# One layer with parallel attention and mLSTM mixers, then gated FFN

A Trainium2 kernel in raw Bass, and a series of changes to it. Each change is traced through the code, then its result is given.

The kernel streams weight chunks of `CH` = 2048 columns by DMA into three `w_raw` slots; ACT rounds each into `w_hi` and DVE (GPSIMD for the first half of chunk 0) forms the remainder `w_lo`, both in a ring of six slots. PE multiplies these with the split activations `hT_hi` and `hT_lo` and accumulates in the four banks of `pp`, while `pa` takes gates, scores and output products. Blocks 0 to 3 leave features on the partitions, blocks 4 to 6 leave tokens there, and blocks 7 to 10 hold the gates. ACT and DVE read the banks for the convolution, softmax, mLSTM weighting, merge and FFN. Counting semaphores such as `chunk_used`, `lo_ready`, `conv_step` and `proj_free` order the engines, with each wait naming the count that its predecessor must have reached.

## The inputs

The reference program's inputs, by name, type and shape:

~~~text
x: float32 [1, 256, 1024]
mix_norm_g: float32 [1, 1024]
w_in: float32 [1, 1024, 5640]
conv_qk: float32 [1, 4, 1024]
b_igate: float32 [1, 4]
b_fgate: float32 [1, 4]
mlstm_norm_g: float32 [1, 512]
w_out_attn: float32 [1, 512, 1024]
w_out_mlstm: float32 [1, 512, 1024]
w_o: float32 [1, 1024, 1024]
ffn_norm_g: float32 [1, 1024]
w_ffn_gate: float32 [1, 1024, 2816]
w_ffn_up: float32 [1, 1024, 2816]
w_ffn_down: float32 [1, 2816, 1024]
final_norm_g: float32 [1024]
~~~

## The kernel

This version passes the check below. Parts that the changes do not touch are left out, as marked.

~~~python
from contextlib import ExitStack
import concourse.bass as bass
from concourse import mybir
ALU = mybir.AluOpType
ACT = mybir.ActivationFunctionType
F32 = mybir.dt.float32
F32R = mybir.dt.float32r
BF16 = mybir.dt.bfloat16
P = 128
S = 256
T = S // P
D = 1024
KT = D // P
H_A, D_A = 8, 64
H_M, D_M = 4, 128
W_A, W_M = H_A * D_A, H_M * D_M
CONV = 4
F = 2816
EPS = 1e-6
MASKED = -1e30
LOWEST = -3.0e38
Q_A, K_A, V_A = 0, W_A, 2 * W_A
Q_M = 3 * W_A
K_M, V_M, O_M = Q_M + W_M, Q_M + 2 * W_M, Q_M + 3 * W_M
I_M = Q_M + 4 * W_M
G_A = I_M + 2 * H_M
G_M = G_A + D
CH = 2048
RAW = 3
RING = 6
BLOCKS = [Q_M, K_M, Q_A, K_A, V_A, V_M, O_M, G_A, G_A + 512, G_M, G_M + 512]
FEATURE_MAJOR = 4
GATES = 7
NB = len(BLOCKS)
C_OUT = 2 * NB
C_WO = C_OUT + 4
C_FFN = C_WO + 4
FG = F // 256
FIRST = 0
HALVES = (slice(0, D // 2), slice(D // 2, D))
WARM = 32
AHEAD = 4
def slot_of(c):
    return c % RING
def build(nc, x, mix_norm_g, w_in, conv_qk, b_igate, b_fgate, mlstm_norm_g, w_out_attn,
# ... lines 46 to 55 left out
    with ExitStack() as ctx:
        def sb(name, shape, dt=F32):
            return ctx.enter_context(nc.sbuf_tensor(name, shape, dt))
        def sem(name):
            return ctx.enter_context(nc.semaphore(name))
# ... lines 61 to 120 left out
        pp = ctx.enter_context(nc.psum_tensor("pp", [P, 4, 512], F32))
        pa = ctx.enter_context(nc.psum_tensor("pa", [P, 4, 512], F32))
# ... lines 123 to 145 left out
        normed = sem("normed")
        squares_warm = sem("squares_warm")
        first_half_loaded = sem("first_half_loaded")
        first_half_hi = sem("first_half_hi")
        first_half_lo = sem("first_half_lo")
        vec_turned = sem("vec_turned")
        vcol_set = sem("vcol_set")
        turned = sem("turned")
        hT_hi_set = sem("hT_hi_set")
        hT_lo_set = sem("hT_lo_set")
        wif_hi_set = sem("wif_hi_set")
        wif_lo_set = sem("wif_lo_set")
        wif_padded = sem("wif_padded")
        tile0_done = sem("tile0_done")
        proj_free = [sem(f"proj_free{s}") for s in range(2)]
        tap3_done = sem("tap3_done")
        conv_step = sem("conv_step")
        silu_done = sem("silu_done")
        gates_done = sem("gates_done")
        gate_rows_set = sem("gate_rows_set")
        log_done = sem("log_done")
        exp1_done = sem("exp1_done")
        scans_done = sem("scans_done")
        exp_m_done = sem("exp_m_done")
        cols_turned = sem("cols_turned")
        m_spread = sem("m_spread")
        rcol_set = sem("rcol_set")
        w_exp_done = sem("w_exp_done")
        w_masked = sem("w_masked")
        qk_m_done = sem("qk_m_done")
        w_ready = sem("w_ready")
        v_ml_set = sem("v_ml_set")
        scores_done = sem("scores_done")
        scores_read = sem("scores_read")
        nsmax_set = sem("nsmax_set")
        exp_done = sem("exp_done")
        prob_ready = sem("prob_ready")
# ... lines 183 to 229 left out
        def as_source(ap, src):
            return ap.rearrange("p (k n) -> p k n", n=src.shape[-1])
        @block.sync
        def _(sp):
            def load(c, src):
                if c >= RAW:
                    sp.wait_ge(lo_ready, c - RAW + 1)
                if c == RAW:
                    sp.wait_ge(first_half_lo, 1)
                if c == 0:
                    sp.dma_start(as_source(w_raw[:, 0, 0:CH // 2], src), src[:, 0:4]).then_inc(first_half_loaded, 16)
                    sp.dma_start(as_source(w_raw[:, 0, CH // 2:CH], src), src[:, 4:8]).then_inc(chunk_loaded[0], 16)
                else:
                    sp.dma_start(as_source(w_raw[:, c % RAW, :], src), src).then_inc(chunk_loaded[c % RAW], 16)
# ... lines 244 to 284 left out
        def _(pool):
            steps = [0]
            def link(ins):
                steps[0] += 1
                ins.then_inc(pool_step, 1)
                pool.wait_ge(pool_step, steps[0])
            def rsqrt(n):
                pool.wait_ge(sumsq_done, 2 * n + 1)
                link(nc.gpsimd.tensor_scalar(meansq[:, n:n + 1], sumsq[:, 2 * n:2 * n + 1], EPS, None, ALU.add))
                pool.wait_ge(sumsq_done, 2 * n + 2)
                link(nc.gpsimd.tensor_tensor(meansq[:, n:n + 1], meansq[:, n:n + 1],
                                             sumsq[:, 2 * n + 1:2 * n + 2], ALU.add))
                nc.gpsimd.tensor_tensor(rstd[:, n:n + 1], meansq[:, n:n + 1], minus_half[:, 0:1],
                                        ALU.pow).then_inc(rstd_done, 1)
# ... lines 299 to 306 left out
            nc.gpsimd.tensor_tensor(w_lo[:, 0, 0:CH // 2], w_raw[:, 0, 0:CH // 2],
                                    w_hi[:, 0, 0:CH // 2].bitcast(F32), ALU.subtract).then_inc(first_half_lo, 1)
            nc.gpsimd.memset(row_one, 1.0).then_inc(ones_set, 1)
            link(nc.gpsimd.memset(sel, 0.0))
# ... lines 311 to 343 left out
        def _(act):
            def split_hi(c):
                act.wait_ge(chunk_loaded[c % RAW], 16 * (c // RAW + 1))
                if c >= RING:
                    act.wait_ge(chunk_used, c - RING + 1)
                nc.scalar.activation(w_hi[:, slot_of(c), :], w_raw[:, c % RAW, :], ACT.Copy).then_inc(hi_ready, 1)
            def square(n, h, wait, value):
                act.wait_ge(wait, value)
                if n:
                    act.wait_ge(sumsq_done, 2 * n + h - 1)
                half = slice(512 * h, 512 * (h + 1))
                nc.scalar.activation(o_sb[:, half], x_t[:, n % 2, half], ACT.Square, scale=D ** -0.5,
                                     accum_out=sumsq[:, 2 * n + h:2 * n + h + 1]).then_inc(sumsq_done, 1)
            def turn_hi(e, t, banks, which=(0, 1)):
                for b in which:
                    act.wait_ge(turned, 2 * e + b + 1)
                    nc.scalar.activation(hT_hi[:, 4 * b:4 * b + 4, t * P:(t + 1) * P],
                                         banks[b].rearrange("p (k n) -> p k n", k=4), ACT.Copy).then_inc(hT_hi_set, 1)
            def tap3(c):
                b, h = divmod(c, 2)
                act.wait_ge(chunk_used, c + 1)
                if c == 0:
                    act.wait_ge(vcol_set, 1)
                for f in range(2):
                    ft = 4 * b + 2 * h + f
                    col = 4 + 3 * 8 + ft
                    ins = nc.scalar.activation(qk_m[:, ft, :], pp[:, 2 * (b % 2) + h, f * S:(f + 1) * S],
                                               ACT.Copy, scale=vcol[:, col:col + 1])
                ins.then_inc(tap3_done, 1)
            def copy_qk(c):
                b, h = divmod(c, 2)
                act.wait_ge(chunk_used, c + 1)
                ft = 4 * (b - 2) + 2 * h
                nc.scalar.activation(qk_a[:, ft:ft + 2, :],
                                     pp[:, 2 * (b % 2) + h, :].rearrange("p (f n) -> p f n", f=2),
                                     ACT.Copy).then_inc(proj_free[b % 2], 1)
            def read_gate(c):
                b, h = divmod(c, 2)
                act.wait_ge(chunk_used, c + 1)
                n = 2 * ((b - GATES) % 2) + h
                nc.scalar.activation((region_a, region_b)[(b - GATES) // 2][:, 512 * n:512 * (n + 1)],
                                     pp[:, 2 * (b % 2) + h, :], ACT.Sigmoid).then_inc(proj_free[b % 2], 1)
            def merged_hi(j):
                act.wait_ge(merged, j + 1)
                nc.scalar.activation(hT_hi[:, 2 * j:2 * j + 2, :], qk_m[:, 2 * j:2 * j + 2, :], ACT.Copy
                                     ).then_inc(m_hi_set, 1)
            def read_block(b, dst, func):
                for t in range(T):
                    if t == 0:
                        act.wait_ge(tile0_done, b - FEATURE_MAJOR + 1)
                    else:
                        act.wait_ge(chunk_used, 2 * b + 2)
                    nc.scalar.activation(dst(t), pp[:, 2 * (b % 2) + t, :], func).then_inc(proj_free[b % 2], 1)
            def softmax_exp(p):
                act.wait_ge(nsmax_set, p + 1)
                for e in range(2):
                    for lo, hi, q in ((0, 128, 0), (128, 384, 1)):
                        n = 4 * p + 2 * e + q
                        part = prob[:, p % 2, e, lo:hi]
                        ins = nc.scalar.activation(part, part, ACT.Exp, bias=nsmax[:, n:n + 1],
                                                   scale=D_A ** -0.5, accum_out=ssum[:, n:n + 1])
                ins.then_inc(exp_done, 1)
            def copy_pT(p):
                act.wait_ge(prob_turned, p + 1)
                if p:
                    act.wait_ge(pv_done, p)
                else:
                    act.wait_ge(m_spread, 1)
                for e in range(2):
                    ins = nc.scalar.activation(pT[:, e, :], pa[:, 2 + e, 0:384], ACT.Copy)
                ins.then_inc(pT_set, 1)
            def ya_hi(p):
                act.wait_ge(pv_done, p + 1)
                nc.scalar.activation(yT_hi[:, p, :], pa[:, 0, 0:S], ACT.Copy).then_inc(ya_hi_set, 1)
            act.wait_ge(squares_warm, 1)
            nc.scalar.activation(sinv[:, 0:8], minus_half[:, :], ACT.Square)
# ... lines 420 to 423 left out
            act.wait_ge(first_half_loaded, 16)
            nc.scalar.activation(w_hi[:, 0, 0:CH // 2], w_raw[:, 0, 0:CH // 2], ACT.Copy).then_inc(first_half_hi, 1)
            turn_hi(0, 0, (pa[:, 0, :], pa[:, 1, :]), (1,))
            turn_hi(1, 1, (pp[:, 2, :], pp[:, 3, :]))
            act.wait_ge(chunk_loaded[0], 16)
            nc.scalar.activation(w_hi[:, 0, CH // 2:CH], w_raw[:, 0, CH // 2:CH], ACT.Copy).then_inc(hi_ready, 1)
            for c in range(1, AHEAD):
                split_hi(c)
                if c == 2:
                    act.wait_ge(wif_padded, 2)
                    nc.scalar.activation(wif[:, :, 0:36], wif_pad, ACT.Copy).then_inc(wif_hi_set, 1)
                    nc.scalar.activation(wif[:, :, 36:64], wif_pad[:, :, 4:32], ACT.Copy).then_inc(wif_hi_set, 1)
            for c in range(C_OUT):
                if c == 1:
                    act.wait_ge(sel_set, 1)
                    nc.scalar.activation(sel_r, sel, ACT.Copy).then_inc(sel_r_set, 1)
                    nc.scalar.activation(m_rows, sel[:, 0:S], ACT.Copy, scale=0.0).then_inc(sel_r_set, 1)
                if c == 2:
                    act.wait_ge(gate_rows_set, 1)
# ... lines 443 to 445 left out
                if c == 3:
                    act.wait_ge(scans_done, 1)
                    nc.scalar.activation(m_rows[0:H_M, :], row_m, ACT.Copy).then_inc(mrow_hi_set, 1)
                    nc.scalar.activation(row_e, row_e, ACT.Exp, scale=-1.0).then_inc(exp_m_done, 1)
                if c in (4, 5):
# ... lines 451 to 530 left out
            def hidden(i, g):
                def two(ap):
                    return ap[:, g % 2, :].rearrange("p (f n) -> p f n", f=2)
                act.wait_ge(chunk_used, i * 6 + (C_FFN + 3 * g))
                if i is not FIRST:
                    act.wait_ge(a_lo_set, i * 2 + (g - 1))
                nc.scalar.activation(two(hid), pa[:, 0:2, S:2 * S], ACT.Copy).then_inc(gate_rest, 1)
                act.wait_ge(chunk_used, i * 6 + (C_FFN + 3 * g + 1))
                nc.scalar.activation(two(up_sum), pa[:, 2:4, S:2 * S], ACT.Copy).then_inc(up_rest, 1)
                act.wait_ge(gate_summed, i * 2 + g)
                nc.scalar.activation(hid[:, g % 2, :], hid[:, g % 2, :], ACT.Silu).then_inc(silu_f_done, 1)
                act.wait_ge(prod_done, i * 2 + g + 1)
                if i is not FIRST:
                    act.wait_ge(chunk_used, i * 6 + (C_FFN + 3 * g - 1))
                nc.scalar.activation(yT_hi[:, 2 * (g % 2):2 * (g % 2) + 2, :],
                                     hid[:, g % 2, :].rearrange("p (f n) -> p f n", f=2), ACT.Copy
                                     ).then_inc(a_hi_set, 1)
            hidden(FIRST, 1)
            with act.Fori(1, (FG - 1) // 2) as i:
                for j in range(2):
                    c = C_FFN + 2 + 3 * j
                    for r in range(3):
                        act.wait_ge(chunk_loaded[(c + r) % RAW], i * 32 + 16 * ((c + r) // RAW + 1))
                        act.wait_ge(chunk_used, i * 6 + (c + r - RING + 1))
                        nc.scalar.activation(w_hi[:, slot_of(c + r), :], w_raw[:, (c + r) % RAW, :], ACT.Copy
                                             ).then_inc(hi_ready, 1)
# ... lines 557 to 571 left out
            act.wait_ge(out11_ready, 1)
            act.dma_start(out_d[:, 1, HALVES[1]], rb_t[:, 1, HALVES[1]]).then_inc(stored, 16)
        @block.vector
        def _(dve):
            steps = [0]
            def link(ins):
                steps[0] += 1
                ins.then_inc(dve_step, 1)
                dve.wait_ge(dve_step, steps[0])
            def split_lo(c):
                dve.wait_ge(hi_ready, c + 1)
                nc.vector.tensor_tensor(w_lo[:, slot_of(c), :], w_raw[:, c % RAW, :],
                                        w_hi[:, slot_of(c), :].bitcast(F32), ALU.subtract).then_inc(lo_ready, 1)
            def turn_lo(e, t, banks):
                for b, bank in enumerate(banks):
                    dve.wait_ge(hT_hi_set, 2 * e + b + 1)
                    part = (slice(None), slice(4 * b, 4 * b + 4), slice(t * P, (t + 1) * P))
                    nc.vector.tensor_tensor(hT_lo[part], bank.rearrange("p (k n) -> p k n", k=4),
                                            hT_hi[part].bitcast(F32), ALU.subtract).then_inc(hT_lo_set, 1)
            def conv(c):
                b, h = divmod(c, 2)
                dve.wait_ge(tap3_done, c + 1)
                for s in range(1, CONV):
                    for f in range(2):
                        ft = 4 * b + 2 * h + f
                        col = 4 + (CONV - 1 - s) * 8 + ft
                        n = 6 * c + 2 * (s - 1) + f
                        if s > 1:
                            dve.wait_ge(conv_step, n - 1)
                        ins = nc.vector.scalar_tensor_tensor(
                            out=qk_m[:, ft, s:S], in0=pp[:, 2 * (b % 2) + h, f * S:(f + 1) * S - s],
                            scalar=vcol[:, col:col + 1], in1=qk_m[:, ft, s:S], op0=ALU.mult, op1=ALU.add)
                        ins.then_inc(conv_step, 1)
            def score_w(h):
                dve.wait_ge(qk_m_done, h + 1)
                if h == 0:
                    dve.wait_ge(w_masked, 2)
                nc.vector.scalar_tensor_tensor(out=wm[:, h, :], in0=pa[:, h % 2, 0:384], scalar=D_M ** -0.5,
                                               in1=wm[:, h, :], op0=ALU.mult, op1=ALU.mult).then_inc(w_ready, 1)
            def score_max(p):
                dve.wait_ge(alibi_set, 2)
                if p >= 2:
                    dve.wait_ge(prob_turned, p - 1)
                for e in range(2):
                    dve.wait_ge(scores_done, 2 * p + e + 1)
                    for lo, hi, q in ((0, 128, 0), (128, 384, 1)):
                        n = 4 * p + 2 * e + q
                        ins = nc.vector.tensor_tensor_reduce(
                            out=prob[:, p % 2, e, lo:hi], in0=pa[:, 2 + e, lo:hi],
                            in1=alibi[:, 2 * p + e, lo:hi], scale=1.0, scalar=LOWEST, op0=ALU.add,
                            op1=ALU.max, accum_out=smax[:, n:n + 1])
                    ins.then_inc(scores_read, 1)
# ... lines 624 to 626 left out
            def prob_scale(p):
                dve.wait_ge(exp_done, p + 1)
                link(nc.vector.reciprocal(sinv[:, 4 * p:4 * p + 4], ssum[:, 4 * p:4 * p + 4]))
                for e in range(2):
                    for lo, hi, q in ((0, 128, 0), (128, 384, 1)):
                        n = 4 * p + 2 * e + q
                        part = prob[:, p % 2, e, lo:hi]
                        ins = nc.vector.tensor_scalar(part, part, sinv[:, n:n + 1], None, ALU.mult)
                ins.then_inc(prob_ready, 1)
            def ya_lo(p):
                dve.wait_ge(ya_hi_set, p + 1)
                nc.vector.tensor_tensor(yT_lo[:, p, :], pa[:, 0, 0:S], yT_hi[:, p, :].bitcast(F32),
                                        ALU.subtract).then_inc(ya_lo_set, 1)
            def head_out(h):
                dve.wait_ge(num_done, h + 1)
                if h == 0:
                    dve.wait_ge(proj_free[0], 6)
                both = pa[:, 1, 0:2 * (D_M + 1)].rearrange("p (t n) -> p t n", t=T)
                link(nc.vector.scalar_tensor_tensor(
# ... lines 646 to 663 left out
            def merge_attention(n):
                if n == 0:
                    dve.wait_ge(proj_free[0], 10)
                    dve.wait_ge(proj_free[1], 8)
                dve.wait_ge(chunk_used, C_OUT + 2 * n + 1)
                part = region_a[:, 1024 * n:1024 * (n + 1)]
                nc.vector.tensor_tensor(part, (pa, pp)[n][:, 0:2, :].rearrange("p b n -> p (b n)"), part, ALU.mult)
            def merge_mlstm(n):
                dve.wait_ge(chunk_used, C_OUT + 2 * n + 2)
                for b in range(2):
                    part = slice(512 * (2 * n + b), 512 * (2 * n + b + 1))
                    link(nc.vector.tensor_tensor(region_b[:, part], (pa, pp)[n][:, 2 + b, :], region_b[:, part],
                                                 ALU.mult))
                    nc.vector.tensor_tensor(region_a[:, part], region_a[:, part], region_b[:, part], ALU.add
                                            ).then_inc(merged, 1)
            def merged_lo(j):
                dve.wait_ge(m_hi_set, j + 1)
                nc.vector.tensor_tensor(hT_lo[:, 2 * j:2 * j + 2, :], qk_m[:, 2 * j:2 * j + 2, :],
                                        hT_hi[:, 2 * j:2 * j + 2, :].bitcast(F32), ALU.subtract
                                        ).then_inc(m_lo_set, 1)
            def residual(t, n, bank, done, value, ready):
                half = slice(512 * n, 512 * (n + 1))
                dve.wait_ge(done, value)
                nc.vector.tensor_tensor(x_t[:, t, half], bank, x_t[:, t, half], ALU.add).then_inc(ready, 1)
            def norm(n, gain):
                t = n % 2
                dve.wait_ge(rstd_done, n + 1)
                for h in range(2):
                    half = slice(512 * h, 512 * (h + 1))
                    nc.vector.scalar_tensor_tensor(out=rb_t[:, t, half], in0=x_t[:, t, half],
                                                   scalar=rstd[:, n:n + 1], in1=gain[:, half],
                                                   op0=ALU.mult, op1=ALU.mult).then_inc(normed, 1)
# ... lines 696 to 701 left out
            nc.vector.tensor_tensor(w_lo[:, 0, CH // 2:CH], w_raw[:, 0, CH // 2:CH],
                                    w_hi[:, 0, CH // 2:CH].bitcast(F32), ALU.subtract).then_inc(lo_ready, 1)
            dve.wait_ge(vec_turned, 1)
            nc.vector.tensor_copy(vcol[:, :], pp[:, 1, 0:36]).then_inc(vcol_set, 1)
# ... lines 706 to 716 left out
            for c in range(C_OUT):
                if c == 2:
                    dve.wait_ge(gates_done, 1)
                    dve.wait_ge(bif_loaded, 32)
                    nc.vector.tensor_scalar(row_i, pa[0:H_M, 0, 0:S], b_if[:, 0:1], None, ALU.add)
                    link(nc.vector.tensor_scalar(row_f, pa[32:32 + H_M, 0, 0:S], b_if[:, 1:2], None, ALU.add))
                    nc.vector.tensor_tensor(row_i, pa[64:64 + H_M, 0, 0:S], row_i, ALU.add)
                    link(nc.vector.tensor_tensor(row_f, pa[96:96 + H_M, 0, 0:S], row_f, ALU.add))
                    nc.vector.scalar_tensor_tensor(out=row_l, in0=row_f, scalar=-1.0, in1=row_f, op0=ALU.mult,
                                                   op1=ALU.min).then_inc(gate_rows_set, 1)
                    dve.wait_ge(log_done, 1)
                    dve.wait_ge(ones_set, 1)
                    link(nc.vector.scalar_tensor_tensor(out=row_f, in0=row_f, scalar=0.0, in1=row_l,
                                                        op0=ALU.min, op1=ALU.subtract))
                    link(nc.vector.tensor_tensor_scan(row_b, row_one, row_f, 0.0, ALU.mult, ALU.add))
                    link(nc.vector.tensor_tensor(row_i, row_i, row_b, ALU.subtract))
                    link(nc.vector.tensor_tensor_scan(row_m, row_one, row_i, 0.0, ALU.mult, ALU.max))
                    nc.vector.tensor_tensor(row_e, row_b, row_m, ALU.add).then_inc(scans_done, 1)
                    dve.wait_ge(mrow_hi_set, 1)
                    dve.wait_ge(sel_r_set, 2)
                    nc.vector.tensor_tensor(m_rows[32:32 + H_M, :], row_m, m_rows[0:H_M, :].bitcast(F32),
                                            ALU.subtract).then_inc(mrow_lo_set, 1)
                if c == 4:
                    dve.wait_ge(cols_turned, 1)
                    nc.vector.tensor_copy(rcol[:, :], pa[:, 1, 0:16]).then_inc(rcol_set, 1)
                if c in (6, 8):
                    score_w(c - 6)
                    score_w(c - 5)
                if c == 10:
                    score_max(0)
                if c == 11:
                    prob_scale(0)
                    score_max(1)
                if c == 12:
                    prob_scale(1)
                    dve.wait_ge(cols_turned, 1)
                    dve.wait_ge(m_spread, 1)
                    nc.vector.memset(vm[:, :, :, D_M:D_M + 1], 1.0).then_inc(v_ml_set, 1)
                    for t in range(T):
                        if t == 0:
                            dve.wait_ge(tile0_done, 2)
                        else:
                            dve.wait_ge(chunk_used, 2 * 5 + 2)
                        nc.vector.tensor_copy(vm[:, t, :, 0:D_M],
                                              pp[:, 2 + t, :].rearrange("p (h n) -> p h n", h=H_M)
                                              ).then_inc(proj_free[1], 1)
                if c == 13:
                    ya_lo(0)
# ... lines 765 to 775 left out
                    head_out(1)
                if c == 18:
                    ya_lo(3)
                    head_out(2)
                if c == 19:
                    head_out(3)
                    dve.wait_ge(lnr_set, 1)
                    dve.wait_ge(var_set, H_M)
                    for h in range(H_M):
                        for t in range(T):
                            part = o_t[:, t, h * D_M:(h + 1) * D_M]
                            n = 2 * h + t
                            ins = nc.vector.tensor_scalar(part, part, mv[:, n, 0:1], lnr[:, n:n + 1],
                                                          ALU.subtract, ALU.mult)
                    ins.then_inc(y_normed, 1)
                split_lo(c + AHEAD)
                if c < 4:
                    conv(c)
                if c == 21:
                    for b in range(2):
                        dve.wait_ge(ym_hi_set, b + 1)
                        for f in range(2):
                            h = 2 * b + f
                            ins = nc.vector.scalar_tensor_tensor(
                                out=yT_lo[:, 4 + h, :], in0=pa[:, 2 + b, f * S:(f + 1) * S],
                                scalar=vcol[:, h:h + 1], in1=yT_hi[:, 4 + h, :].bitcast(F32),
                                op0=ALU.mult, op1=ALU.subtract)
                        ins.then_inc(ym_lo_set, 1)
            split_lo(C_WO)
            split_lo(C_WO + 1)
            merge_attention(0)
            split_lo(C_WO + 2)
            merge_mlstm(0)
            merged_lo(0)
            merged_lo(1)
            split_lo(C_WO + 3)
            merge_attention(1)
# ... lines 813 to 831 left out
            dve.wait_ge(silu_f_done, 1)
            dve.wait_ge(chunk_used, C_FFN + 2)
            first = hid[:, 0, :].rearrange("p (t n) -> p t n", t=T)
            nc.vector.tensor_tensor(first, pa[:, 2:4, 256:512], first, ALU.mult).then_inc(prod_done, 1)
# ... lines 836 to 840 left out
            def hidden(i, g):
                def two(ap):
                    return ap[:, g % 2, :].rearrange("p (f n) -> p f n", f=2)
                dve.wait_ge(gate_rest, i * 2 + g)
                nc.vector.tensor_tensor(two(hid), pa[:, 0:2, 0:S], two(hid), ALU.add).then_inc(gate_summed, 1)
                dve.wait_ge(up_rest, i * 2 + g)
                nc.vector.tensor_tensor(two(up_sum), pa[:, 2:4, 0:S], two(up_sum), ALU.add).then_inc(up_summed, 1)
                dve.wait_ge(silu_f_done, i * 2 + g + 1)
                dve.wait_ge(up_summed, i * 2 + g)
# ... lines 850 to 853 left out
                nc.vector.tensor_tensor(yT_lo[part], hid[:, g % 2, :].rearrange("p (f n) -> p f n", f=2),
                                        yT_hi[part].bitcast(F32), ALU.subtract).then_inc(a_lo_set, 1)
            hidden(FIRST, 1)
            with dve.Fori(1, (FG - 1) // 2) as i:
                for j in range(2):
                    c = C_FFN + 2 + 3 * j
                    for r in range(3):
                        dve.wait_ge(hi_ready, i * 6 + (c + r + 1))
                        nc.vector.tensor_tensor(w_lo[:, slot_of(c + r), :], w_raw[:, (c + r) % RAW, :],
                                                w_hi[:, slot_of(c + r), :].bitcast(F32), ALU.subtract
                                                ).then_inc(lo_ready, 1)
                    hidden(i, j)
            split_lo(C_FFN + 2 + 3 * (FG - 1))
# ... lines 867 to 870 left out
            def out_gain(t, half):
                nc.vector.tensor_tensor(rb_t[:, t, half], x_t[:, t, half], gain_fin[:, half], ALU.mult
                                        ).then_inc(gained, 1)
            def out_norm(t, half, ready):
                dve.wait_ge(rstd_done, 5 + t)
                nc.vector.scalar_tensor_tensor(out=rb_t[:, t, half], in0=x_t[:, t, half],
                                               scalar=rstd[:, 4 + t:5 + t], in1=gain_fin[:, half],
                                               op0=ALU.mult, op1=ALU.mult).then_inc(ready, 1)
# ... lines 879 to 887 left out
        def _(pe):
            mm = nc.tensor.matmul
            def feature_chunk(c, bank):
                s = slot_of(c)
                hi, lo = w_hi[:, s, :], w_lo[:, s, :]
                for f in range(2):
                    o = bank[:, f * S:(f + 1) * S]
                    for k in range(KT):
                        w = slice(k * 256 + f * P, k * 256 + (f + 1) * P)
                        mm(o, hi[:, w], hT_hi[:, k, :], start=(k == 0), stop=False)
                        mm(o, hi[:, w], hT_lo[:, k, :], start=False, stop=False)
                        ins = mm(o, lo[:, w], hT_hi[:, k, :], start=False, stop=(k == KT - 1))
                return ins
            def split_chunk(c, banks):
                s = slot_of(c)
                for f in range(2):
                    w = [slice(k * 256 + f * P, k * 256 + (f + 1) * P) for k in range(KT)]
                    for k in range(KT):
                        mm(banks[:, f, :], w_hi[:, s, w[k]], hT[:, k], start=(k == 0), stop=False)
                    for k in range(KT):
                        ins = mm(banks[:, f, 0:S], w_lo[:, s, w[k]], hT_hi[:, k, :], start=False,
                                 stop=(k == KT - 1))
                return ins
            def token_product(o, aT_hi, aT_lo, k, t, w, s, start, stop):
                tok = slice(t * P, (t + 1) * P)
                mm(o, aT_hi[:, k, tok], w_hi[:, s, w], start=start, stop=False)
                mm(o, aT_lo[:, k, tok], w_hi[:, s, w], start=False, stop=False)
                return mm(o, aT_hi[:, k, tok], w_lo[:, s, w], start=False, stop=stop)
            def turn(src, banks, halves=None):
                for b, bank in enumerate(banks):
                    if halves is not None:
                        pe.wait_ge(normed, halves + b + 1)
                    for k in range(4):
                        n = 4 * b + k
                        ins = nc.tensor.transpose(bank[:, k * P:(k + 1) * P], src[:, n * P:(n + 1) * P], ident[:, :])
                    ins.then_inc(turned, 1)
# ... lines 924 to 930 left out
            def gates():
                pe.wait_ge(wif_hi_set, 2)
                pe.wait_ge(wif_lo_set, 1)
                for k in range(KT):
                    mm(pa[0:100, 0, 0:S], wif[:, k, :], hT_hi[:, k, :], start=(k == 0), stop=False)
                    ins = mm(pa[0:100, 0, 0:S], wif[:, k, :], hT_lo[:, k, :], start=False, stop=(k == KT - 1))
                ins.then_inc(gates_done, 1)
# ... lines 938 to 951 left out
            def mlstm_scores(h):
                if h == 0:
                    pe.wait_ge(silu_done, 4)
                    pe.wait_ge(rcol_set, 1)
                if h >= 2:
                    pe.wait_ge(w_ready, h - 1)
                q, k = qk_m[:, h, :], qk_m[:, H_M + h, :]
                mm(pa[:, h % 2, 0:S], k[:, 0:P], q, start=True, stop=True)
                mm(pa[:, h % 2, S:384], k[:, P:S], q[:, P:S], start=True, stop=True).then_inc(qk_m_done, 1)
            def scores(p):
# ... lines 962 to 969 left out
                for e in range(2):
                    half = slice(e * D_A, (e + 1) * D_A)
                    q, k = qk_a[half, p, :], qk_a[half, 4 + p, :]
                    mm(pa[:, 2 + e, 0:P], q[:, 0:P], k[:, 0:P], start=True, stop=True)
                    mm(pa[:, 2 + e, P:384], q[:, P:S], k, start=True, stop=True).then_inc(scores_done, 1)
            def prob_turn(p):
                pe.wait_ge(prob_ready, p + 1)
                pe.wait_ge(scores_read, min(2 * p + 4, H_A))
                if p == 3:
                    pe.wait_ge(pT_set, 3)
                for e in range(2):
                    for n in range(3):
                        ins = nc.tensor.transpose(pa[:, 2 + e, n * P:(n + 1) * P],
                                                  prob[:, p % 2, e, n * P:(n + 1) * P], ident[:, :])
                ins.then_inc(prob_turned, 1)
            def pv(p):
# ... lines 986 to 988 left out
                else:
                    pe.wait_ge(w_ready, H_M)
                    pe.wait_ge(proj_free[0], 4)
                for e in range(2):
                    half = slice(e * D_A, (e + 1) * D_A)
# ... lines 994 to 997 left out
            def numerators(h):
                if h == 0:
                    pe.wait_ge(w_ready, H_M)
                    pe.wait_ge(v_ml_set, 1)
                    pe.wait_ge(proj_free[1], 4)
                else:
                    pe.wait_ge(num_read, h)
                n = D_M + 1
                mm(pa[:, 1, 0:n], wm[:, h, 0:P], vm[:, 0, h, :], start=True, stop=True)
                mm(pa[:, 1, n:2 * n], wm[:, h, P:S], vm[:, 0, h, :], start=True, stop=False)
                mm(pa[:, 1, n:2 * n], wm[:, h, S:384], vm[:, 1, h, :], start=False, stop=True).then_inc(num_done, 1)
            def ym_turn():
                pe.wait_ge(y_normed, 1)
# ... lines 1011 to 1018 left out
            for c in range(C_OUT):
                b, h = divmod(c, 2)
                if c:
                    pe.wait_ge(lo_ready, c + 1)
                if c == 0:
                    hh, hl, lh = (w_hi, hT_hi), (w_hi, hT_lo), (w_lo, hT_hi)
                    order = ((hh, 0), (hl, 0), (hh, 1), (hl, 1), (lh, 1), (lh, 0))
                    for f in range(2):
                        for n, ((w_part, x_part), half) in enumerate(order):
                            pe.wait_ge(((first_half_hi, hi_ready) if w_part is w_hi else
                                        (first_half_lo, lo_ready))[half], 1)
                            pe.wait_ge(hT_hi_set if x_part is hT_hi else hT_lo_set, 3 + half)
                            for k in range(4 * half, 4 * half + 4):
                                ins = mm(pp[:, 0, f * S:(f + 1) * S],
                                         w_part[:, 0, k * 256 + f * P:k * 256 + (f + 1) * P], x_part[:, k, :],
                                         start=(n == 0 and k == 0), stop=(n == 5 and k == 3))
                    ins.then_inc(chunk_used, 1)
                elif b < FEATURE_MAJOR or b >= GATES:
                    if b >= GATES:
                        pe.wait_ge(proj_free[b % 2], 2 * (b // 2 - 1) - 1 + h)
                    elif b >= 2:
                        pe.wait_ge(conv_step, 6 * (c - 3))
                    if c == 1:
                        pe.wait_ge(vcol_set, 1)
                    feature_chunk(c, pp[:, 2 * (b % 2) + h, :]).then_inc(chunk_used, 1)
                else:
                    for t in range(T):
                        if h == 0:
                            pe.wait_ge(proj_free[b % 2], 2 * (b // 2 - 1) - 1 + t)
                        for k in range(4):
                            ins = token_product(pp[:, 2 * (b % 2) + t, :], hT_hi, hT_lo, 4 * h + k, t,
                                                slice(512 * k, 512 * (k + 1)), slot_of(c),
                                                h == 0 and k == 0, h == 1 and k == 3)
                        if h == 1 and t == 0:
                            ins.then_inc(tile0_done, 1)
                    ins.then_inc(chunk_used, 1)
                if c == 1:
                    gates()
                elif c == 5:
                    gate_columns()
                elif c in (6, 8):
                    mlstm_scores(c - 6)
                    mlstm_scores(c - 5)
                elif c in (9, 10):
                    scores(c - 9)
                elif c == 11:
                    prob_turn(0)
# ... lines 1066 to 1087 left out
            for n in range(2):
                banks = (pa, pp)[n]
                for m in range(2):
# ... lines 1091 to 1095 left out
                    elif m == 0:
                        pe.wait_ge(proj_free[0], 10)
                    else:
                        pe.wait_ge(proj_free[1], 8)
                    c = C_OUT + 2 * n + m
                    s = slot_of(c)
                    pe.wait_ge(lo_ready, c + 1)
                    for f in range(4):
                        o = banks[:, 2 * m + f // 2, (f % 2) * S:(f % 2 + 1) * S]
                        for k in range(4):
# ... lines 1106 to 1108 left out
                            ins = mm(o, w_lo[:, s, w], yT_hi[:, 4 * m + k, :], start=False, stop=(k == 3))
                    ins.then_inc(chunk_used, 1)
            for t in range(T):
                for h in range(2):
                    if t == 0:
                        pe.wait_ge(m_lo_set, 2 * h + 2)
                    elif h == 1:
                        turn(rb_t[:, 0], (pa[:, 0, :], pa[:, 1, :]), 4)
                    for n in range(2):
                        c = C_WO + 2 * h + n
                        pe.wait_ge(lo_ready, c + 1)
                        for k in range(4):
                            ins = token_product((pa, pp)[t][:, 2 + n, :], hT_hi, hT_lo, 4 * h + k, t,
                                                slice(512 * k, 512 * (k + 1)), slot_of(c),
                                                h == 0 and k == 0, h == 1 and k == 3)
                        if t == 1:
                            ins.then_inc(chunk_used, 1)
                        elif h == 1:
                            ins.then_inc(wo_half, 1)
            for t in range(T):
                tok = slice(t * P, (t + 1) * P)
                s = slot_of(C_FFN)
                pe.wait_ge(hT_lo_set, 6 + 2 * t)
                pe.wait_ge(lo_ready, C_FFN + 2)
                for k in range(KT):
                    w = (slice(None), slice(s, s + 2), slice(256 * k, 256 * (k + 1)))
                    o = pa[:, 2 + t, :]
                    mm(o, hT_hi[:, k, tok], w_hi[w], start=(k == 0), stop=False)
                    mm(o, hT_lo[:, k, tok], w_hi[w], start=False, stop=False)
                    ins = mm(o, hT_hi[:, k, tok], w_lo[w], start=False, stop=(k == KT - 1))
                    if t == 0 and k == 4:
                        turn(rb_t[:, 1], (pp[:, 0, :], pp[:, 1, :]), 6)
                if t == 1:
                    ins.then_inc(chunk_used, 2)
            def down(a, s, t, k, start, stop):
                for n in range(2):
                    ins = token_product(pp[:, 2 * t + n, :], yT_hi, yT_lo, 2 * a + k, t,
                                        slice(1024 * k + 512 * n, 1024 * k + 512 * (n + 1)), s, start, stop)
                return ins
            def group(i, g):
                start = i is FIRST and g == 1
                c = C_FFN + 3 * g - 1
                for r in range(2):
                    pe.wait_ge(lo_ready, i * 6 + (c + r + 1))
                    if not start:
                        pe.wait_ge((gate_summed, up_summed)[r], i * 2 + (g - 1))
                    elif r == 1:
                        pe.wait_ge(prod_done, 1)
                    split_chunk(c + r, pa[:, 2 * r:2 * r + 2, :]).then_inc(chunk_used, 1)
                    if start and r == 0:
                        pe.wait_ge(prod_done, 1)
                        for f in range(2):
# ... lines 1161 to 1164 left out
                        ins.then_inc(hid_turned, 1)
                pe.wait_ge(lo_ready, i * 6 + (c + 3))
                pe.wait_ge(a_lo_set, i * 2 + g)
                for t in range(T):
                    for k in range(2):
                        ins = down((g - 1) % 2, slot_of(c + 2), t, k, start and k == 0, False)
                ins.then_inc(chunk_used, 1)
            group(FIRST, 1)
            group(FIRST, 2)
# ... lines 1174 to 1176 left out
            c = C_FFN + 2 + 3 * (FG - 1)
            pe.wait_ge(lo_ready, c + 1)
            pe.wait_ge(a_lo_set, FG)
            for t in range(T):
# ... lines 1181 to 1186 left out
_INS = ['x', 'mix_norm_g', 'w_in', 'conv_qk', 'b_igate', 'b_fgate', 'mlstm_norm_g', 'w_out_attn',
        'w_out_mlstm', 'w_o', 'ffn_norm_g', 'w_ffn_gate', 'w_ffn_up', 'w_ffn_down', 'final_norm_g']
def kernel(**inputs):
# ... lines 1190 to 1194 left out
    for name in _INS:
        a = np.ascontiguousarray(inputs[name])
        arrays[f"in_{name}"] = a
        args.append(nc.dram_tensor(f"in_{name}", a.shape, mybir.dt.from_np(a.dtype), kind="ExternalInput").ap())
    args.append(nc.dram_tensor("out_x", (1, S, D), F32, kind="ExternalOutput").ap())
# ... lines 1200 to 1202 left out
~~~

## The check

Each version is built for the chip and then run in the instruction-level simulator with its race detector on. The run must end, and the outputs must be finite and agree with the reference within bounds. A version can fail by a data race (a PSUM bank conflict among them), a semaphore race, a deadlock, NaN or inf, wrong values, a read of memory that it has not written, or a refusal by the build. The simulator fills memory that was never written with NaN and refuses most reads of bytes that still belong to an earlier tile.

## Change 1, to the kernel above

This one passes the check and is taken as given; a later change starts from it.

~~~diff
--- before.py
+++ after.py
@@ -161,6 +161,7 @@
         tap3_done = sem("tap3_done")
         conv_step = sem("conv_step")
         silu_done = sem("silu_done")
+        qk_rest = sem("qk_rest")
         gates_done = sem("gates_done")
         gate_rows_set = sem("gate_rows_set")
         log_done = sem("log_done")
@@ -374,9 +375,8 @@
                 b, h = divmod(c, 2)
                 act.wait_ge(chunk_used, c + 1)
                 ft = 4 * (b - 2) + 2 * h
-                nc.scalar.activation(qk_a[:, ft:ft + 2, :],
-                                     pp[:, 2 * (b % 2) + h, :].rearrange("p (f n) -> p f n", f=2),
-                                     ACT.Copy).then_inc(proj_free[b % 2], 1)
+                nc.scalar.activation(qk_a[:, ft:ft + 2, :], pp[:, 2 * h:2 * h + 2, S:2 * S], ACT.Copy
+                                     ).then_inc(qk_rest, 1)
             def read_gate(c):
                 b, h = divmod(c, 2)
                 act.wait_ge(chunk_used, c + 1)
@@ -602,6 +602,12 @@
                             out=qk_m[:, ft, s:S], in0=pp[:, 2 * (b % 2) + h, f * S:(f + 1) * S - s],
                             scalar=vcol[:, col:col + 1], in1=qk_m[:, ft, s:S], op0=ALU.mult, op1=ALU.add)
                         ins.then_inc(conv_step, 1)
+            def sum_qk(c):
+                b, h = divmod(c, 2)
+                ft = 4 * (b - 2) + 2 * h
+                part = qk_a[:, ft:ft + 2, :]
+                dve.wait_ge(qk_rest, c - 3)
+                nc.vector.tensor_tensor(part, pp[:, 2 * h:2 * h + 2, 0:S], part, ALU.add).then_inc(proj_free[h], 1)
             def score_w(h):
                 dve.wait_ge(qk_m_done, h + 1)
                 if h == 0:
@@ -791,6 +797,8 @@
                 split_lo(c + AHEAD)
                 if c < 4:
                     conv(c)
+                elif c < 8:
+                    sum_qk(c)
                 if c == 21:
                     for b in range(2):
                         dve.wait_ge(ym_hi_set, b + 1)
@@ -1036,15 +1044,20 @@
                 elif b < FEATURE_MAJOR or b >= GATES:
                     if b >= GATES:
                         pe.wait_ge(proj_free[b % 2], 2 * (b // 2 - 1) - 1 + h)
-                    elif b >= 2:
-                        pe.wait_ge(conv_step, 6 * (c - 3))
+                    elif b == 2:
+                        pe.wait_ge(conv_step, 12 * (h + 1))
+                    elif b == 3:
+                        pe.wait_ge(proj_free[h], 1)
                     if c == 1:
                         pe.wait_ge(vcol_set, 1)
-                    feature_chunk(c, pp[:, 2 * (b % 2) + h, :]).then_inc(chunk_used, 1)
+                    if b in (2, 3):
+                        split_chunk(c, pp[:, 2 * h:2 * h + 2, :]).then_inc(chunk_used, 1)
+                    else:
+                        feature_chunk(c, pp[:, 2 * (b % 2) + h, :]).then_inc(chunk_used, 1)
                 else:
                     for t in range(T):
                         if h == 0:
-                            pe.wait_ge(proj_free[b % 2], 2 * (b // 2 - 1) - 1 + t)
+                            pe.wait_ge(proj_free[b % 2], max(2 * (b // 2 - 1) - 1 + t, 2))
                         for k in range(4):
                             ins = token_product(pp[:, 2 * (b % 2) + t, :], hT_hi, hT_lo, 4 * h + k, t,
                                                 slice(512 * k, 512 * (k + 1)), slot_of(c),
~~~

## Change 2, on top of change 1

This one passes the check and is taken as given; a later change starts from it.

~~~diff
--- before.py
+++ after.py
@@ -742,7 +742,7 @@
                     dve.wait_ge(sel_r_set, 2)
                     nc.vector.tensor_tensor(m_rows[32:32 + H_M, :], row_m, m_rows[0:H_M, :].bitcast(F32),
                                             ALU.subtract).then_inc(mrow_lo_set, 1)
-                if c == 4:
+                if c == 5:
                     dve.wait_ge(cols_turned, 1)
                     nc.vector.tensor_copy(rcol[:, :], pa[:, 1, 0:16]).then_inc(rcol_set, 1)
                 if c in (6, 8):
~~~

## Change 3, on top of change 2

~~~diff
--- before.py
+++ after.py
@@ -1057,7 +1057,7 @@
                 else:
                     for t in range(T):
                         if h == 0:
-                            pe.wait_ge(proj_free[b % 2], max(2 * (b // 2 - 1) - 1 + t, 2))
+                            pe.wait_ge(proj_free[b % 2], 2 * (b // 2 - 1) - 1 + t)
                         for k in range(4):
                             ins = token_product(pp[:, 2 * (b % 2) + t, :], hT_hi, hT_lo, 4 * h + k, t,
                                                 slice(512 * k, 512 * (k + 1)), slot_of(c),
~~~

The change removes the floor of 2 from the count of `proj_free[b % 2]` that PE awaits before each token tile of the token-major blocks. Two things are to be checked: whether the wait at block 4, tile 0 covers `copy_qk(6)` and `sum_qk(6)` reading bank 0 of `pp`, and whether block 5, tile 0 is ordered after `sum_qk(7)` has read bank 2.

In the version it starts from, `sum_qk(4)` and `sum_qk(6)` each raise `proj_free[0]` by one. At block 4, tile 0, `2 * (b // 2 - 1) - 1 + t` is 1, a count that PE already obtained ahead of chunk 6. `copy_qk(6)` starts on `chunk_used` 7, raised by chunk 6, and reads columns `S:2 * S` of banks 0 and 1. It signals only `qk_rest`, which DVE awaits in `sum_qk(6)`; that sum makes the count 2. The `lo_ready` wait at 9 is no substitute: `split_lo(8)` stands in DVE's step 4, ahead of `sum_qk(4)`. PE's first product of block 4 therefore writes bank 0 of `pp` with ACT's read of it, and DVE's, unordered. The Trainium skill's PSUM page makes any two engines on one bank and quadrant at the same time collide, whatever the columns.

Block 5, tile 0 also awaits only 1, which `sum_qk(5)` gives; `sum_qk(7)` makes the 2, so this wait does not cover its read of bank 2. Ahead of block 5, though, PE awaits `proj_free[1]` at 2 in `scores(0)`, which does cover it; block 4 stands earlier in PE's queue, and the race is at bank 0.

Verdict: it fails with a data race.

Result: the version failed with a data race.

~~~text
PsumBankConflict: PSUM bank conflict (core 0): PE WRITE(pp) and the earlier Activation READ(pp) both use PSUM bank 0, partitions 0-31, and nothing orders them: the earlier instruction is Activation instruction #52 and engine PE is only synchronized with Activation instructions through #50. Two engines may not access one 2048-byte PSUM bank within the same 32-partition quadrant at the same time, reads included and whether or not their bytes overlap (here partitions 0-127 on Activation and 0-127 on PE): the bank is one single-ported RAM per partition and the hardware does not arbitrate. On trn2 the NEFF runs to completion and NRT reports TRAINIUM_NC_ERROR_TYPE_PSUM_COLLISION (NRT_EXEC_COMPLETED_WITH_ERR, code 1004), a colliding read can return corrupted data and a colliding Activation or DVE write is mostly dropped; measured for every pairing of a PE write, an Activation read or write and a DVE read or write in one block, clean across quadrants and across banks. Order the two with a semaphore wait, or put them on different banks. (neuron-cc's scheduler fences such pairs, in a pass concourse does not run; Tile serializes the accesses to each PSUM bank.)
[cut]
~~~

## Change 4, to the kernel above

~~~diff
--- before.py
+++ after.py
@@ -1036,11 +1036,16 @@
                 elif b < FEATURE_MAJOR or b >= GATES:
                     if b >= GATES:
                         pe.wait_ge(proj_free[b % 2], 2 * (b // 2 - 1) - 1 + h)
-                    elif b >= 2:
-                        pe.wait_ge(conv_step, 6 * (c - 3))
+                    elif b == 2:
+                        pe.wait_ge(conv_step, 12 * (h + 1))
+                    elif b == 3:
+                        pe.wait_ge(proj_free[h], 1)
                     if c == 1:
                         pe.wait_ge(vcol_set, 1)
-                    feature_chunk(c, pp[:, 2 * (b % 2) + h, :]).then_inc(chunk_used, 1)
+                    if b in (2, 3):
+                        split_chunk(c, pp[:, 2 * h:2 * h + 2, :]).then_inc(chunk_used, 1)
+                    else:
+                        feature_chunk(c, pp[:, 2 * (b % 2) + h, :]).then_inc(chunk_used, 1)
                 else:
                     for t in range(T):
                         if h == 0:
~~~

The change makes PE compute chunks 4 to 7 with `split_chunk` into two `pp` banks each, with new `conv_step` and `proj_free[h]` waits. Two things are to be checked: whether the single bank that `copy_qk` reads holds both finished feature tiles of its chunk, and whether the wait on `proj_free[h]` at chunks 6 and 7 covers every read of the banks they overwrite.

`split_chunk` puts chunk 4's two feature tiles in banks 0 and 1, one each, with the `hT_lo` products left apart in columns `S:2 * S`. `copy_qk(4)` still reads `pp[:, 2 * (b % 2) + h, :]`, which is bank 0 alone, and splits it as two tiles. It gets the two unsummed halves of one tile. `copy_qk(5)` reads bank 1, which holds chunk 4's second tile, not chunk 5. The values in `qk_a` are wrong.

Chunk 6 takes banks 0 and 1 again and awaits `proj_free[0]` at 1. `copy_qk` raises `proj_free[b % 2]`, so for block 2 both calls raise `proj_free[0]`: `copy_qk(4)` makes it 1 and `copy_qk(5)` makes it 2. `copy_qk(5)` starts on `chunk_used` 6, raised by chunk 5, and reads bank 1. The count of 1 lets PE into chunk 6 on `copy_qk(4)` alone, and the `f` = 1 products write bank 1 with that ACT read unordered. This race occurs during the run, ahead of any comparison of outputs, so it is met before the wrong values.

Verdict: it fails with a data race.

Result: the version failed with a data race.

~~~text
PsumBankConflict: PSUM bank conflict (core 0): Activation READ(pp) and the earlier PE WRITE(pp) both use PSUM bank 1, partitions 0-31, and nothing orders them: the earlier instruction is PE instruction #351 and engine Activation is only synchronized with PE instructions through #329. Two engines may not access one 2048-byte PSUM bank within the same 32-partition quadrant at the same time, reads included and whether or not their bytes overlap (here partitions 0-127 on PE and 0-127 on Activation): the bank is one single-ported RAM per partition and the hardware does not arbitrate. On trn2 the NEFF runs to completion and NRT reports TRAINIUM_NC_ERROR_TYPE_PSUM_COLLISION (NRT_EXEC_COMPLETED_WITH_ERR, code 1004), a colliding read can return corrupted data and a colliding Activation or DVE write is mostly dropped; measured for every pairing of a PE write, an Activation read or write and a DVE read or write in one block, clean across quadrants and across banks. Order the two with a semaphore wait, or put them on different banks. (neuron-cc's scheduler fences such pairs, in a pass concourse does not run; Tile serializes the accesses to each PSUM bank.)
[cut]
~~~

## Change 5, to the kernel above

~~~diff
--- before.py
+++ after.py
@@ -1044,7 +1044,7 @@
                 else:
                     for t in range(T):
                         if h == 0:
-                            pe.wait_ge(proj_free[b % 2], 2 * (b // 2 - 1) - 1 + t)
+                            pe.wait_ge(proj_free[b % 2], max(2 * (b // 2 - 1) - 1 + t, 2))
                         for k in range(4):
                             ins = token_product(pp[:, 2 * (b % 2) + t, :], hT_hi, hT_lo, 4 * h + k, t,
                                                 slice(512 * k, 512 * (k + 1)), slot_of(c),
~~~

The change sets a floor of 2 on the count of `proj_free[b % 2]` that PE awaits before each token tile of the token-major blocks. Two things are to be checked: whether `copy_qk(5)` and `copy_qk(7)` can finish without PE work queued behind the raised waits of blocks 4 and 5, and whether every tile's count still covers the last reader of the bank it overwrites.

`copy_qk(5)` awaits `chunk_used` at 6 and `copy_qk(7)` awaits 8, raised by chunks 5 and 7, which PE issues ahead of chunk 8 and block 4. Only tile 0 of blocks 4 and 5 gets a different count, 2 instead of 1; tile 1 had `1 + t`, already 2. Between the two tiles' waits PE issues four `token_product` calls and no increment: `tile0_done` needs `h == 1`, and `chunk_used` follows both tiles. No engine can be waiting for anything from that stretch, so asking for 2 one tile sooner closes no circle.

Bank 0 is last read by `copy_qk(4)` and bank 1 by `copy_qk(5)`, which bring `proj_free[0]` to 1 and 2. Banks 2 and 3 are last read by `copy_qk(6)` and `copy_qk(7)`, which bring `proj_free[1]` to 1 and 2. A count of 2 covers each pair. In block 6 the expression gives 3 and 4, above the floor, which are the two increments of `read_block(4)`. `max` lowers no count, so every bank is free when PE writes it.

Verdict: it passes the check.

Result: the version passed the check.
